# A change to a kernel

A Trainium2 kernel in Tile. Each change is traced through the code before it is run; then its result is given, and at the end why.

## The inputs

From the reference program:

~~~python
D_MODEL = 1024
BATCH = 1
SEQ = 256
DEPTH = 2
GRID_W = 64
CTX_LEN = 256
D_MIX = D_MODEL
POOL_WINDOWS = (2, 4, 8, 16)
POOL_GROUPS = len(POOL_WINDOWS)
POOL_WIDTH = D_MIX // 4
POOL_GC = POOL_WIDTH // POOL_GROUPS
HEAD_DIM = 64
N_HEADS = (D_MIX // 2) // HEAD_DIM
N_KV_HEADS = 2
GQA_GROUP = N_HEADS // N_KV_HEADS
ATTN_WIDTH = N_HEADS * HEAD_DIM
KV_WIDTH = N_KV_HEADS * HEAD_DIM
WINDOW = 128
BLOCK = 128
ROPE_BASE = 10000.0
FOUR_WIDTH = D_MIX - POOL_WIDTH - ATTN_WIDTH
FOUR_GROUPS = 4
FOUR_GC = FOUR_WIDTH // FOUR_GROUPS
POOL_OFF = 0
Q_OFF = POOL_OFF + POOL_WIDTH
K_OFF = Q_OFF + ATTN_WIDTH
V_OFF = K_OFF + KV_WIDTH
FOUR_OFF = V_OFF + KV_WIDTH
IN_WIDTH = FOUR_OFF + FOUR_WIDTH
N_EXPERT_GROUPS = 4
EXPERTS_PER_GROUP = 4
N_EXPERTS = N_EXPERT_GROUPS * EXPERTS_PER_GROUP
TOP_K_IN_GROUP = 2
D_EXPERT = D_MODEL // 2
EPS = 1e-6
NEG_INF = -1e30
kernel_name = "hybrid_pool_swa_fourier_hmoe_dit"
_drawn_inputs = setup_inputs
def setup_inputs(seed: int = 0) -> dict:
    key = jax.random.key(seed)
    ks = jax.random.split(key, 24)
    f32 = jnp.float32
    D = D_MODEL
    nrm = lambda k, shape, s: jax.random.normal(k, shape, f32) * s
    return {
        "x": nrm(ks[0], (BATCH, SEQ, D), 1.0),
        "c": nrm(ks[1], (BATCH, D), 1.0),
        "ctx": nrm(ks[2], (BATCH, CTX_LEN, D), 1.0),
        "c_ctx": nrm(ks[3], (D,), 1.0),
        "w_mod": nrm(ks[4], (DEPTH, D, 6 * D), 0.5 * D ** -0.5),
        "b_mod": nrm(ks[5], (DEPTH, 6 * D), 0.02),
        "norm1_g": 1.0 + nrm(ks[6], (DEPTH, D), 0.05),
        "w_in": nrm(ks[7], (DEPTH, D, IN_WIDTH), D ** -0.5),
        "q_norm_g": 1.0 + nrm(ks[8], (DEPTH, HEAD_DIM), 0.05),
        "k_norm_g": 1.0 + nrm(ks[9], (DEPTH, HEAD_DIM), 0.05),
        "attn_sink": nrm(ks[10], (DEPTH, N_HEADS), 0.5),
        "pool_w": nrm(ks[11], (DEPTH, POOL_GROUPS, POOL_GC, POOL_GC), POOL_GC ** -0.5),
        "pool_scale": 1.0 + nrm(ks[12], (DEPTH, POOL_WIDTH), 0.05),
        "four_w": nrm(ks[13], (DEPTH, FOUR_GROUPS, FOUR_GC, FOUR_GC), FOUR_GC ** -0.5),
        "w_out": nrm(ks[14], (DEPTH, D_MIX, D), D_MIX ** -0.5),
        "norm2_g": 1.0 + nrm(ks[15], (DEPTH, D), 0.05),
        "w_grp": nrm(ks[16], (DEPTH, D, N_EXPERT_GROUPS), D ** -0.5),
        "b_grp": nrm(ks[17], (DEPTH, N_EXPERT_GROUPS), 0.01),
        "w_rtr": nrm(ks[18], (DEPTH, D, N_EXPERTS), D ** -0.5),
        "b_rtr": nrm(ks[19], (DEPTH, N_EXPERTS), 0.01),
        "w_gate": nrm(ks[20], (DEPTH, N_EXPERTS, D, D_EXPERT), D ** -0.5),
        "w_up": nrm(ks[21], (DEPTH, N_EXPERTS, D, D_EXPERT), D ** -0.5),
        "w_down": nrm(ks[22], (DEPTH, N_EXPERTS, D_EXPERT, D), D_EXPERT ** -0.5),
    }
def setup_inputs(seed=0):
    import zlib
    import numpy as np
    out = dict(_drawn_inputs(seed))
    spreads = {}
    factors = {'norm1_g': 3.666,
     'q_norm_g': 8.0,
     'k_norm_g': 8.0,
     'attn_sink': 8.0,
     'pool_scale': 4.346,
     'b_grp': 64.0,
     'b_rtr': 36.299,
     'norm2_g': 3.112}
    for name, (base, spread) in spreads.items():
        noise = np.random.default_rng([zlib.crc32(name.encode()), seed]).standard_normal(out[name].shape)
        drawn = base * np.exp(spread * noise) if base else spread * noise
        out[name] = __import__('jax').numpy.asarray(drawn.astype(out[name].dtype))
    for name, factor in factors.items():
        out[name] = (out[name] * factor).astype(out[name].dtype)
    return out
~~~

## The kernel

This version passes the check below. Parts that the changes do not touch are left out, as marked.

~~~python
import itertools
import math
from contextlib import ExitStack
import numpy as np
import concourse.bacc as bacc
import concourse.bass as bass
import concourse.tile as tile
from concourse import mybir
from concourse.bass_utils import run_bass_kernel_spmd
F32 = mybir.dt.float32
F32R = mybir.dt.float32r
I32 = mybir.dt.int32
AF = mybir.ActivationFunctionType
ALU = mybir.AluOpType
AX = mybir.AxisListType
PSUM = bass.MemoryType.PSUM
P = 128
L = 2
D = 1024
KD = 8
N = 256
T = 512
DE = 512
EPS = 1e-6
NH = 8
SCALE = 0.125
BIGNEG = -8e30
CAP = {0: 96, 1: 64}
PAR_BMOD, PAR_NG, PAR_WR, PAR_BR, PAR_PSC = 0, 96, 128, 448, 488
PAR_W = 492
CO_ID, CO_U, CO_ONE, CO_TOK, CO_SLOT, CO_DESC = 0, 128, 256, 384, 896, 908
CO_W = 912
MC_COS, MC_SIN, MC_MASK, MC_POOL, MC_DFT, MC_CB = 0, 128, 256, 512, 1600, 2624
MC_W = 2880
BAND = 136
ML_G, ML_SINK, ML_PW, ML_FW = 0, 128, 136, 392
ML_W = 520
def build(tc, ctx, a, cap=CAP):
    nc = tc.nc
    V, S, G, PE = nc.vector, nc.scalar, nc.gpsimd, nc.tensor
    cst = ctx.enter_context(tc.tile_pool(name="cst", bufs=1))
    ring = ctx.enter_context(tc.tile_pool(name="ring", bufs=5))
    ps = ctx.enter_context(tc.tile_pool(name="ps", bufs=2, space=PSUM))
    dram = ctx.enter_context(tc.tile_pool(name="dram", bufs=1, space=bass.MemoryType.DRAM))
    h2d = dram.tile([T, D], F32, name="h2d")
    def acc():
        return ps.tile([P, 512], F32, tag="acc", name="acc", bufs=4)
    def aux():
        return ps.tile([P, 512], F32, tag="aux", name="aux", bufs=2)
    def tmp():
        return ps.tile([P, 512], F32, tag="tmp", name="tmp", bufs=2)
    def load(src):
        t = ring.tile([P, 4096], F32, tag="w", name="w")
        n = int(np.prod(src.shape[1:]))
        d = t[:, :n]
        if len(src.shape) == 3:
            d = d.rearrange("p (a b) -> p a b", a=src.shape[1])
        elif len(src.shape) == 4:
            d = d.rearrange("p (a b c) -> p a b c", a=src.shape[1], b=src.shape[2])
        nc.sync.dma_start(d, src)
        return d
    def split(hi, lo, x):
        return S.copy(hi, x), V.tensor_tensor(lo, x, hi.bitcast(F32), op=ALU.subtract)
    def load_split(src):
        return drain(load_split_parts(src))
    def load_split_parts(src, pinned=False):
        w = load(src)
        a_, b_ = w.shape[1], w.shape[2]
        parts = [ring.tile([P, 4096], F32R, tag="w", name="w" + x)[:, :a_ * b_].rearrange("p (a b) -> p a b", a=a_)
                 for x in "hl"]
        for i in range(a_):
            for x in split(parts[0][:, i], parts[1][:, i], w[:, i]):
                if pinned:
                    tc.keep_in_program_order(x)
            yield parts
    def product(out, lhs, rhs, start, stop):
        PE.matmul(out, lhs[0], rhs[0], start=start, stop=False, skip_group_check=True)
        PE.matmul(out, lhs[0], rhs[1], start=False, stop=False, skip_group_check=True)
        PE.matmul(out, lhs[1], rhs[0], start=False, stop=stop, skip_group_check=True)
    c2 = cst.tile([P, KD, 32], F32, name="c2")
    nc.sync.dma_start(c2, a["c2"])
    par = cst.tile([P, PAR_W], F32, name="par")
    nc.sync.dma_start(par, a["par"])
    co = cst.tile([P, CO_W], F32, name="co")
    nc.sync.dma_start(co, a["co"])
    xT = cst.tile([P, KD, T], F32, name="xT")
    for k in range(0, KD, 4):
        nc.sync.dma_start(xT[:, k:k + 4, :], a["xT"][:, k:k + 4, :])
    ident = co[:, CO_ID:CO_ID + P]
    upper = co[:, CO_U:CO_U + P]
    ones = co[:, CO_ONE:CO_ONE + P]
    tokid = co[:, CO_TOK:CO_TOK + T]
    slotid = co[:, CO_SLOT:CO_SLOT + 12]
    desc = co[:, CO_DESC:CO_DESC + 4]
    eps = cst.tile([P, 1], F32, name="eps")
    V.memset(eps, EPS)
    warm = cst.tile([P, 1], F32, name="warm")
    sc2 = c2
    S.activation(sc2, c2, AF.Silu)
    modT = [cst.tile([P, 48, 2], F32, name=f"modT{l}") for l in range(L)]
    s1 = [[cst.tile([P, KD, 2], F32, name=f"s{l}{i}") for i in range(2)] for l in range(L)]
    def transpose(out, in_):
        PE.transpose(out, in_, ident)
    def mod_stretch(l, st, pool, pinned=()):
# ... lines 105 to 115 left out
        ms = pool.tile([P, 512], F32, tag="ob", name="ms", bufs=1)
# ... lines 117 to 134 left out
    class Squares:
        def __init__(self, nt, pool, ps, tag="s512", bufs=4, ptag=None):
            self.nt, self.n, self.pool = nt, nt * P, pool
            self.tag, self.bufs = tag, bufs
            if ptag:
                t = pool.tile([P, 2, T], F32, tag=ptag, name="part", bufs=1)
                self.parts = [t[:, i] for i in range(2)]
            else:
                self.parts = [pool.tile([P, T], F32, tag="pT", name="part", bufs=2) for _ in range(2)]
            self.st = ps()
        def add(self, k):
# ... lines 146 to 149 left out
            sq = pool.tile([P, T], F32, tag=self.tag, name="sq", bufs=self.bufs)
# ... lines 151 to 154 left out
            else:
                self.parts.append(sq)
                self.column(k - 6)
        def column(self, i):
            for tt in range(self.nt):
                PE.matmul(self.st[:, tt:tt + 1], self.parts[i][:, tt * P:(tt + 1) * P], ones[:, 0:1],
                          start=(i == 0 and tt == 0), stop=(i == 3), skip_group_check=True)
        def rstd(self):
            self.column(2)
            self.column(3)
            rs = cst.tile([P, 4], F32, tag="rs", name="rs", bufs=2)
            S.activation(rs[:, :self.nt], self.st[:, :self.nt], AF.Sqrt, bias=eps, scale=1.0 / D)
            V.reciprocal(rs[:, :self.nt], rs[:, :self.nt])
            return rs
    def spread(out, x, pool, eng):
        for i in range(x.shape[1]):
            dg = pool.tile([P, P], F32, tag="dg", name="dg", bufs=2)
            eng.tensor_scalar(dg, ident, x[:, i:i + 1], None, op0=ALU.mult)
            PE.matmul(out[:, i * P:(i + 1) * P], ones, dg, start=True, stop=True)
    def norm_split(l, keep, pool, rb):
        parts = [keep.tile([P, KD, T], F32R, tag="h" + x, name="h" + x, bufs=1) for x in "hl"]
        sh = modT[l][:, 0:8, :]
        for k in range(KD):
            t = keep.tile([P, T], F32, tag="s512", name="hx", bufs=4)
# ... lines 179 to 186 left out
    def merge(main, *fillers):
        fill = itertools.chain(*fillers)
        out = None
        for out in main:
            next(fill, None)
        for _ in fill:
            pass
        return out
    def drain(g):
        out = None
        for out in g:
            pass
        return out
    def mixers(l, keep, pool, rb, w0, mods, box):
        nt = 4 if l == 0 else 2
        n = nt * P
        ml = pool.tile([P, ML_W], F32, name="ml")
        mc = pool.tile([P, MC_W], F32, name="mc")
        gq, gk = [ml[:, ML_G + i * 64:ML_G + (i + 1) * 64] for i in range(2)]
        sink = ml[:, ML_SINK:ML_SINK + 8]
        nsink = pool.tile([P, 8], F32, name="nsink")
        hgen = norm_split(l, keep, pool, rb)
        qa = [acc() for _ in range(nt)]
        ka = [aux() for _ in range(2)]
        for half in range(2):
# ... lines 212 to 214 left out
            for kk in range(4):
                k = half * 4 + kk
                h = next(hgen)
                for tt in range(4):
                    lhs = [x[:, k, tt * P:(tt + 1) * P] for x in h]
                    if tt < nt:
                        product(qa[tt], lhs, [x[:, kk, 0:512] for x in w], k == 0, k == KD - 1)
                    product(ka[tt // 2][:, (tt % 2) * 256:(tt % 2) * 256 + 256], lhs, [x[:, kk, 512:768] for x in w],
                            k == 0 and tt % 2 == 0, k == KD - 1)
                if half == 0:
                    nw = next(w1)
            w = nw
        pt = pool.tile([P, 6 * n], F32, tag="pt", name="pt", bufs=1)
# ... lines 228 to 235 left out
        vt = pool.tile([P, 4, P], F32, name="vt")
# ... lines 237 to 242 left out
        pf = pool.tile([P, nt, 512], F32, tag="pf", name="pf", bufs=1)
# ... lines 244 to 254 left out
        kT = pool.tile([P, 2, T], F32, name="kT")
        qT = pool.tile([P, 4, n], F32, tag="qT", name="qT", bufs=1)
        for tt in range(4):
            lo = 0 if tt < nt else 8
            nh = 10 - lo
            sq = pool.tile([P, 640], F32, tag="s640", name="sqk", bufs=2)
# ... lines 261 to 263 left out
            ss = pool.tile([P, 10], F32, tag="ss", name="ss", bufs=2)
            V.tensor_reduce(ss[:, :nh], sq[:, :nh * 64].rearrange("p (h c) -> p h c", c=64), axis=AX.X, op=ALU.add)
            S.activation(ss[:, :nh], ss[:, :nh], AF.Sqrt, bias=eps, scale=1.0 / 64)
            rq = pool.tile([P, 10], F32, tag="rq", name="rq", bufs=2)
# ... lines 268 to 270 left out
            kd = pool.tile([P, 2, 2, 64], F32, tag="kd", name="kd", bufs=1)
            if tt < 2:
# ... lines 273 to 275 left out
                t1 = pool.tile([P, 640], F32, tag="s640", name="t1", bufs=2)
# ... lines 277 to 279 left out
                t2 = pool.tile([P, 640], F32, tag="s640", name="t2", bufs=2)
# ... lines 281 to 289 left out
                qr = keep.tile([P, 512], F32, tag="s512", name="qr", bufs=4)
                V.tensor_tensor(qr, t1[:, 0:512], t2[:, 0:512], op=ALU.add)
            else:
# ... lines 293 to 295 left out
                if tt < nt:
                    qr = keep.tile([P, 512], F32, tag="s512", name="qr", bufs=4)
# ... lines 298 to 308 left out
        mix = [keep.tile([P, KD, T], F32R, tag="h" + x, name="m" + x, bufs=1) for x in "hl"]
        late = pool.tile([P, 6 * n], F32, tag="pt", name="late", bufs=1)
        def scores(tt, c):
# ... lines 312 to 327 left out
            for e in range(2):
                h = 2 * c + e
                pr = keep.tile([P, 512], F32, tag="s512", name="pr", bufs=4)
                S.activation(pr[:, :nk * P], sp[e][:, :nk * P], AF.Exp, bias=nm[:, h:h + 1], scale=SCALE,
                             accum_out=sums[:, h:h + 1])
                prs.append(pr)
            return prs
        def attend():
            todo = [(tt, c) for tt in range(nt) for c in range(4)]
            for tt in range(nt):
                soft[tt] = [pool.tile([P, 8], F32, tag=x, name=x, bufs=2) for x in ("sums", "nm", "mx")]
# ... lines 339 to 345 left out
            for i, (tt, c) in enumerate(todo):
# ... lines 347 to 353 left out
                for e in range(2):
# ... lines 355 to 357 left out
                    pT = keep.tile([P, 512], F32, tag="pT", name="pT", bufs=2)
                    if e:
                        S.copy(pT[:, :nk * P], t[:, :nk * P])
                    else:
                        V.tensor_copy(pT[:, :nk * P], t[:, :nk * P])
                    pTs.append(pT)
                yield
                if i + 2 < len(todo):
                    t2, c2_ = todo[i + 2]
                    if t2 not in soft:
                        soft[t2] = [pool.tile([P, 8], F32, tag=x, name=x, bufs=2) for x in ("sums", "nm", "mx")]
# ... lines 369 to 379 left out
                if c == 3:
                    sums, nm, mx = soft[tt]
                    es = pool.tile([P, 8], F32, tag="es", name="es", bufs=2)
# ... lines 383 to 385 left out
                    rd = pool.tile([P, 8], F32, tag="rd", name="rd", bufs=2)
                    V.reciprocal(rd, es)
                    obt = pool.tile([P, 512], F32, tag="ob", name="ob", bufs=1)
# ... lines 389 to 395 left out
        def back(tt, obt):
            t = tmp()
            for c in range(4):
                transpose(t[:, c * P:(c + 1) * P], obt[:, c * P:(c + 1) * P])
            split(mix[0][:, 2:6, tt * P:(tt + 1) * P], mix[1][:, 2:6, tt * P:(tt + 1) * P],
                  t.rearrange("p (h c) -> p h c", h=4))
# ... lines 402 to 452 left out
        def shift():
            t = pool.tile([P, 6 * n], F32, tag="pt", name="sh", bufs=1)
            box.append(t)
            for s in range(nt // 2):
                for i in range(2):
                    b = aux()
                    for c in range(4):
                        dg = pool.tile([P, P], F32, tag="dg", name="dg", bufs=2)
# ... lines 461 to 466 left out
        def project(half):
            w = load_split(a["w_out"][l, half])
            for d in range(KD):
                y = aux() if half == 0 else acc()
                for i, mk in enumerate(((0, 1, 6, 7), (2, 3, 4, 5))[half]):
                    product(y[:, :n], [x[:, i, d * P:(d + 1) * P] for x in w], [x[:, mk, :n] for x in mix],
                            i == 0, i == 3)
                for s in range(nt // 2):
                    V.scalar_tensor_tensor(xT[:, d, s * N:(s + 1) * N], y[:, s * N:(s + 1) * N],
                                           modT[l][:, 16 + d, s:s + 1], xT[:, d, s * N:(s + 1) * N],
                                           op0=ALU.mult, op1=ALU.add)
                yield d
        merge(attend(), mods[0], pooling(), fourier(), shift(), mods[1], project(0))
        yield from project(1)
    class Router:
        def __init__(self, l, nt, keep, pool, room):
            self.l, self.nt, self.keep = l, nt, keep
            n = nt * P
            wr = par[:, PAR_WR + l * 160:PAR_WR + (l + 1) * 160].rearrange("p (k c) -> p k c", k=KD)
            wb = wr[:, :, None, :].to_broadcast([P, KD, 2, 20])
            sh = modT[l][:, 24:32, :]
            t = pool.tile([P, 640], F32, tag="s640", name="ws", bufs=2)
# ... lines 489 to 494 left out
            self.cst = keep.tile([P, 2, 20], F32, name="cst")
# ... lines 496 to 501 left out
            self.xt = [(pool if l == 0 else keep).tile([P, nt, 512], F32, tag=("qT", "pf")[i] if l == 0 else "xt",
                                                       name="xt", bufs=1 if l == 0 else 2) for i in range(2)]
            self.sq = Squares(nt, keep, tmp)
            self.lp = tmp()
        def new(self, name, *shape):
            w = int(np.prod(shape))
            t = self.room[:, self.used:self.used + w]
            self.used += w
            if len(shape) == 2:
                t = t.rearrange("p (a b) -> p a b", a=shape[0])
            return t
        def scaled(self, k):
            xs = self.keep.tile([P, T], F32, tag="s512", name="xs", bufs=4)
            for s in range(self.nt // 2):
                sl = slice(s * N, (s + 1) * N)
                if s:
                    S.activation(xs[:, sl], xT[:, k, sl], AF.Copy, scale=s1[self.l][1][:, k, s:s + 1])
                else:
                    V.tensor_scalar(xs[:, sl], xT[:, k, sl], s1[self.l][1][:, k, s:s + 1], None, op0=ALU.mult)
            return xs
        def products(self, k, xs):
            for tt in range(self.nt):
                PE.matmul(self.lp[:, tt * 20:(tt + 1) * 20], xT[:, k, tt * P:(tt + 1) * P], self.ws[:, k, tt // 2, :],
                          start=(k == 0 and tt == 0), stop=(k == KD - 1), skip_group_check=True)
            t = acc()
            for tt in range(self.nt):
                transpose(t[:, tt * P:(tt + 1) * P], xs[:, tt * P:(tt + 1) * P])
            S.copy(self.xt[k // 4][:, :, (k % 4) * P:(k % 4 + 1) * P],
                   t[:, :self.nt * P].rearrange("p (t c) -> p t c", t=self.nt))
        def chunks(self, done):
            last = None
            for d in done:
                self.sq.add(d)
                xs = self.scaled(d)
                if last is not None:
                    self.products(d - 1, last)
                last = xs
            self.products(KD - 1, last)
        def h2(self, tt, i, rs, eng):
            x = self.xt[i][:, tt, :]
            sh = self.sh[:, tt // 2, i * 512:(i + 1) * 512]
            if eng is V:
                tc.keep_in_program_order(
                    V.scalar_tensor_tensor(x, x, rs[:, tt:tt + 1], sh, op0=ALU.mult, op1=ALU.add))
            else:
                S.activation(x, x, AF.Copy, scale=rs[:, tt:tt + 1])
                G.tensor_tensor(x, x, sh, op=ALU.add)
    def route(l, nt, rp, rt, rs, filler):
        W = 384 if l == 0 else 256
        n = nt * P
        new = rt.new
        def b4(x, m):
            return x[:, :, None].to_broadcast([P, nt, m])
# ... lines 555 to 560 left out
        for x in pieces[:npool]:
            rt.h2(*x, rs, G)
        dbc = desc[:, None, :].to_broadcast([P, nt, 4])
        def first_max(x, name):
            m = new(name + "m", nt)
            V.tensor_reduce(m, x, axis=AX.X, op=ALU.max)
            e = new(name + "e", nt, 4)
            V.tensor_tensor(e, x, b4(m, 4), op=ALU.is_equal)
            V.tensor_tensor(e, e, dbc, op=ALU.mult)
            w = new(name + "w", nt)
            V.tensor_reduce(w, e, axis=AX.X, op=ALU.max)
            oh = new(name + "o", nt, 4)
            V.tensor_tensor(oh, e, b4(w, 4), op=ALU.is_equal)
            return m, oh, w
        def softmax_z(x, m, name):
            d = new(name + "d", nt, 4)
            V.tensor_tensor(d, x, b4(m, 4), op=ALU.subtract)
            S.activation(d, d, AF.Exp)
            z = new(name + "z", nt)
            V.tensor_reduce(z, d, axis=AX.X, op=ALU.add)
            r = new(name + "r", nt)
            V.reciprocal(r, z)
            return d, r
# ... lines 584 to 595 left out
        M = [new(f"M{i}", nt, 16) for i in range(3)]
# ... lines 597 to 612 left out
        for x in pieces[npool:]:
            rt.h2(*x, rs, V)
        R = new("R", 2, nt)
        J = new("J", 2, nt)
# ... lines 617 to 621 left out
        vec = rp.tile([P, 4, nt], F32, name="vec")
        gs = vec[:, 0:2, :]
        V.scalar_tensor_tensor(gs, J, 64.0, R, op0=ALU.mult, op1=ALU.add)
        if l == 0:
# ... lines 626 to 639 left out
        t = new("e2t", nt, 4)
        V.tensor_tensor(t, el, o2, op=ALU.mult)
        pe2 = new("pe2", nt)
        V.tensor_reduce(pe2, t, axis=AX.X, op=ALU.add)
        V.tensor_tensor(pe2, pe2, rl, op=ALU.mult)
        den = new("den", nt)
        V.tensor_tensor(den, rl, pe2, op=ALU.add)
        rden = new("rden", nt)
        V.reciprocal(rden, den)
        V.tensor_tensor(rl, rl, pg, op=ALU.mult)
        V.tensor_tensor(pe2, pe2, pg, op=ALU.mult)
        V.tensor_tensor(vec[:, 2, :], rl, rden, op=ALU.mult)
        V.tensor_tensor(vec[:, 3, :], pe2, rden, op=ALU.mult)
        if l == 0:
            for tt, i in pieces:
                nc.scalar.dma_start(h2d[tt * P:(tt + 1) * P, i * 512:(i + 1) * 512], rt.xt[i][:, tt, :])
        wov = new("wov", 2, nt)
        V.tensor_tensor(wov, ov, vec[:, 2:4, :], op=ALU.mult)
        gov = rp.tile([P, nt, 16], F32, name="gov")
        V.tensor_tensor(gov, M[0], b4(wov[:, 0, :], 16), op=ALU.mult)
        V.tensor_tensor(M[1], M[1], b4(wov[:, 1, :], 16), op=ALU.mult)
        V.tensor_tensor(gov, gov, M[1], op=ALU.add)
        anyv = new("anyv", 1)
        V.tensor_reduce(anyv, ov, axis=AX.XY, op=ALU.add)
        ap_ = tmp()
        PE.matmul(ap_[:, 0:1], ones, anyv, start=True, stop=True)
        flag = rp.tile([P, 1], I32, name="flag")
        V.tensor_copy(flag, ap_[:, 0:1])
        fv = nc.values_load(flag[0:1, 0:1], min_val=0, max_val=4096,
                            skip_runtime_bounds_check_because="a count of at most 1024 pairs")
        return vec, gov, fv
    def parts(nt, xt, h2):
        for i in range(2):
            for tt in range(nt):
                hi = h2[0][:, tt, i * 512:(i + 1) * 512]
                S.copy(hi, xt[i][:, tt, :])
                (V, G)[tt % 2].tensor_tensor(h2[1][:, tt, i * 512:(i + 1) * 512], xt[i][:, tt, :], hi.bitcast(F32),
                                             op=ALU.subtract)
    def overflow(l, nt, h2, gov, fv, pool):
        with tc.If(fv > 0):
            for tt in range(nt):
                hm = pool.tile([P, D], F32, tag="xg", name="hm", bufs=3)
                if l == 0:
                    nc.sync.dma_start(hm, h2d[tt * P:(tt + 1) * P, :])
                else:
                    V.tensor_tensor(hm, h2[0][:, tt, :].bitcast(F32), h2[1][:, tt, :].bitcast(F32), op=ALU.add)
                hx = pool.tile([P, KD, P], F32, tag="ohx", name="hx", bufs=1)
                for i in range(2):
                    t = tmp()
                    for c in range(4):
                        transpose(t[:, c * P:(c + 1) * P], hm[:, (i * 4 + c) * P:(i * 4 + c + 1) * P])
                    V.tensor_copy(hx[:, i * 4:i * 4 + 4, :], t.rearrange("p (c t) -> p c t", c=4))
                for e in range(16):
                    q, j = divmod(e, 4)
                    up = []
                    for src in (a["wg"], a["wu"]):
                        g = acc()
                        for ch in range(4):
                            w = pool.tile([P, 2, DE], F32, tag="xg", name="ow", bufs=3)
                            nc.sync.dma_start(w, src[l, q, ch][:, :, j, :])
                            for kk in range(2):
                                k = ch * 2 + kk
                                PE.matmul(g, hx[:, k, :], w[:, kk, :], start=(k == 0), stop=(k == KD - 1))
                        up.append(g)
                    av = pool.tile([P, DE], F32, tag="sg", name="oa", bufs=3)
                    S.activation(av, up[0], AF.Silu)
                    V.tensor_tensor(av, av, up[1], op=ALU.mult)
                    t = tmp()
                    for f in range(4):
                        transpose(t[:, f * P:(f + 1) * P], av[:, f * P:(f + 1) * P])
                    at = pool.tile([P, 4, P], F32, tag="sg", name="oat", bufs=3)
                    V.tensor_copy(at, t.rearrange("p (f t) -> p f t", f=4))
                    for hf in range(2):
                        y = acc()
                        for c in range(2):
                            w = pool.tile([P, 2, DE], F32, tag="xg", name="ow", bufs=3)
                            nc.sync.dma_start(w, a["wd"][l, q, hf * 2 + c][:, :, j, :])
                            for ff in range(2):
                                f = c * 2 + ff
                                PE.matmul(y, at[:, f, :], w[:, ff, :], start=(f == 0), stop=(f == 3))
                        ya = pool.tile([P, 512], F32, tag="sg", name="ya", bufs=3)
                        V.tensor_scalar(ya, y, gov[:, tt, e:e + 1], None, op0=ALU.mult)
                        t = tmp()
                        for c in range(4):
                            transpose(t[:, c * P:(c + 1) * P], ya[:, c * P:(c + 1) * P])
                        for c in range(4):
                            k = hf * 4 + c
                            V.scalar_tensor_tensor(xT[:, k, tt * P:(tt + 1) * P], t[:, c * P:(c + 1) * P],
                                                   modT[l][:, 40 + k, tt // 2:tt // 2 + 1],
                                                   xT[:, k, tt * P:(tt + 1) * P], op0=ALU.mult, op1=ALU.add)
    def gather(l, nt, q, h2, vec, XT, pool, tags):
        W = XT.shape[2]
        sv = pool.tile([P, 2, nt], F32, tag="sv", name="sv", bufs=2)
        V.tensor_scalar(sv, vec[:, 0:2, :], float(1 - q * W), None, op0=ALU.add)
        OH = []
        for tt in range(nt):
            t = pool.tile([P, T], F32, tag=tags[0], name="sj", bufs=2)[:, :W]
            V.tensor_scalar(t, tokid[:, :W], sv[:, 0, tt:tt + 1], None, op0=ALU.is_equal)
            o = pool.tile([P, T], F32R, tag=tags[1], name="OH", bufs=4)[:, :W]
            V.scalar_tensor_tensor(o, tokid[:, :W], sv[:, 1, tt:tt + 1], t, op0=ALU.is_equal, op1=ALU.add)
            OH.append(o)
        for k in range(KD):
            y = tmp()
            i = 0
            for tt in range(nt):
                for x in h2:
                    PE.matmul(y[:, :W], x[:, tt, k * P:(k + 1) * P], OH[tt], start=(i == 0), stop=(i == 2 * nt - 1))
                    i += 1
            if k % 2:
                S.copy(XT[:, k, :], y[:, :W])
            else:
                V.tensor_copy(XT[:, k, :], y[:, :W])
        return XT
    def experts(l, nt, h2, vec, gov, fv, XT, xpool, pool, last):
        n = nt * P
        nst = 3 if l == 0 else 2
        W = nst * P
        def slots(q, look=l == 0):
            SS = pool.tile([P, nst, n], F32R, tag="SS", name="SS", bufs=2)
            sids = [slotid[:, q * nst + st:q * nst + st + 1] for st in range(nst)]
            xg = [fetch(sid) for sid in sids] if look else None
            for st, sid in enumerate(sids):
                t = pool.tile([P, n], F32, tag="sj", name="sj", bufs=2)
                V.tensor_scalar(t, bc[:, 0, :n], sid, None, op0=ALU.is_equal)
                V.scalar_tensor_tensor(SS[:, st, :], bc[:, 1, :n], sid, t, op0=ALU.is_equal, op1=ALU.add)
            return SS, xg
        def fetch(sid):
            ix = pool.tile([P, 1], F32, tag="ix", name="ix", bufs=2)
            t = pool.tile([P, 2, n], F32, tag="sk", name="sk", bufs=1)
            V.scalar_tensor_tensor(t, bc[:, 0:2, :n], sid, tokid[:, None, :n].to_broadcast([P, 2, n]),
                                   op0=ALU.is_equal, op1=ALU.mult, accum_out=ix)
            ii = pool.tile([P, 1], I32, tag="ii", name="ii", bufs=3)
            V.tensor_scalar(ii, ix, -1.0, 0.0, op0=ALU.add, op1=ALU.max)
            xg = pool.tile([P, D], F32, tag="xg", name="xg", bufs=3)
            G.indirect_dma_start(out=xg, out_offset=None, in_=h2d[:, :],
                                 in_offset=bass.IndirectOffsetOnAxis(ap=ii[:, :1], axis=0))
            return xg
        def turn(xg, XT):
            for i in range(2):
                for st in range(nst):
                    tp = tmp()
                    for c in range(4):
                        transpose(tp[:, c * P:(c + 1) * P], xg[st][:, (i * 4 + c) * P:(i * 4 + c + 1) * P])
                    d, s_ = XT[:, i * 4:i * 4 + 4, st * P:(st + 1) * P], tp.rearrange("p (c t) -> p c t", c=4)
                    if st % 2:
                        S.copy(d, s_)
                    else:
                        V.tensor_copy(d, s_)
                    yield
        def gates(q):
            gt = pool.tile([P, nst], F32, tag="gt", name="gt", bufs=2)
            for st in range(nst):
                sid = slotid[:, q * nst + st:q * nst + st + 1]
                t = pool.tile([P, 2, n], F32, tag="sk", name="sk", bufs=1)
                V.scalar_tensor_tensor(t, bc[:, 0:2, :n], sid, bc[:, 2:4, :n], op0=ALU.is_equal, op1=ALU.mult,
                                       accum_out=gt[:, st:st + 1])
            return gt
        def tiles(k, last_k, lhs, w, out):
            seq = []
            for pr in range(2):
                for e in range(2):
                    j = 2 * pr + e
                    seq.append((out[pr][e * 64:(e + 1) * 64, :], lhs[:, j * 64:(j + 1) * 64], w[:, j, :]))
            if nst == 3:
                b = [(out[2][32 * j:32 * j + 32, :], lhs[:, 256 + 32 * j:256 + 32 * j + 32], w[:, j, :])
                     for j in range(4)]
                seq = seq + b if k % 2 == 0 else b + seq
            for o, lh, r in seq:
                PE.matmul(o, lh, r, start=(k == 0), stop=last_k, skip_group_check=True)
        bc = pool.tile([P, 4, n], F32, name="bc")
        def rows(vs):
            for v in vs:
                bp = acc()
                spread(bp, vec[:, v, :], pool, V)
                S.copy(bc[:, v, :n], bp[:, :n])
        pending = []
        sq = []
        for q in range(4):
            ga = [acc() for _ in range(nst)]
            for ch in range(4):
                w = load(a["wg"][l, q, ch])
                for kk in range(2):
                    k = ch * 2 + kk
                    tiles(k, k == KD - 1, XT[:, k, :], w[:, kk], ga)
                if ch == 0:
                    while pending:
                        pending.pop()()
                if ch == 1 and q == 0:
                    rows(range(4))
                    SS, _ = slots(0, False)
            sg = []
            for st in range(nst):
                t = pool.tile([P, DE], F32, tag="sg", name="sg", bufs=3)
                S.activation(t, ga[st], AF.Silu)
                sg.append(t)
            ua = [acc() if i < nst - 2 else aux() for i in range(nst)]
            for ch in range(4):
                w = load(a["wu"][l, q, ch])
                for kk in range(2):
                    k = ch * 2 + kk
                    tiles(k, k == KD - 1, XT[:, k, :], w[:, kk], ua)
            gt = gates(q)
            turning = iter(())
            if q < 3:
                nSS, xg = slots(q + 1)
                XT = xpool.tile([P, KD, W], F32, tag="XT", name="XT", bufs=1)
                if l == 0:
                    turning = turn(xg, XT)
                else:
                    gather(l, nt, q + 1, h2, vec, XT, pool, ("sj", "OH"))
            next(turning, None)
            next(turning, None)
            aT = pool.tile([P, 4, W], F32, tag="aT", name="aT", bufs=1)
            for st in range(nst):
                V.scalar_tensor_tensor(sg[st], ua[st], gt[:, st:st + 1], sg[st], op0=ALU.mult, op1=ALU.mult)
                tp = tmp()
                for f in range(4):
                    transpose(tp[:, f * P:(f + 1) * P], sg[st][:, f * P:(f + 1) * P])
                V.tensor_copy(aT[:, :, st * P:(st + 1) * P], tp.rearrange("p (f t) -> p f t", f=4))
            def down(hf, between=None):
                da = [acc() if hf == 0 or i < nst - 2 else aux() for i in range(nst)]
                for c in range(2):
                    w = load(a["wd"][l, q, hf * 2 + c])
                    for ff in range(2):
                        f = c * 2 + ff
                        tiles(f, f == 3, aT[:, f, :], w[:, ff], da)
                        next(turning, None)
                    if between and c == 0:
                        between()
                return da
            def halves(da):
                oh = pool.tile([P, nst, 512], F32R, tag="oh", name="oh", bufs=2)
                ol = pool.tile([P, nst, 512], F32R, tag="ol", name="ol", bufs=2)
                for st in range(nst):
                    S.copy(oh[:, st, :], da[st])
                    V.tensor_tensor(ol[:, st, :], da[st], oh[:, st, :].bitcast(F32), op=ALU.subtract)
                return oh, ol
            def combine(hf, parts, q=q, SS=SS):
                for kk in range(4):
                    k = hf * 4 + kk
                    y = tmp()
                    i = 0
                    for st in range(nst):
                        for o in parts:
                            PE.matmul(y[:, :n], o[:, st, kk * P:(kk + 1) * P], SS[:, st, :], start=(i == 0),
                                      stop=(i == 2 * nst - 1))
                            i += 1
                    for s in range(nt // 2):
                        x = xT[:, k, s * N:(s + 1) * N]
                        g = modT[l][:, 40 + k, s:s + 1]
                        if (k + s) % 3 == 2:
                            t = pool.tile([P, N], F32, tag="yg", name="yg", bufs=2)
                            S.activation(t, y[:, s * N:(s + 1) * N], AF.Copy, scale=g)
                            G.tensor_tensor(x, x, t, op=ALU.add)
                        else:
                            V.scalar_tensor_tensor(x, y[:, s * N:(s + 1) * N], g, x, op0=ALU.mult, op1=ALU.add)
                    if not last and q == 3:
                        if k == 0:
                            tc.keep_in_program_order(S.activation(warm, eps, AF.Sqrt))
                            sq.append(Squares(4, pool, acc, "sq", 4, "sk"))
                        sq[0].add(k)
                    if last and q == 3:
                        nc.scalar.dma_start(a["out"][:, k, :], xT[:, k, 0:N])
            if not last and q == 3:
                w0 = load_split(a["w_qkv"][l + 1, 0])
            d0 = down(0)
            p0 = halves(d0)
            d1 = down(1, (lambda: combine(0, p0)) if q == 3 else None)
            if q < 3:
                combine(0, p0)
            p1 = halves(d1)
            if q == 3:
                combine(1, p1)
            else:
                pending.append(lambda c=combine, p=p1: c(1, p))
                SS = nSS
            if q == 1:
                overflow(l, nt, h2, gov, fv, pool)
        return None if last else (sq[0].rstd(), w0)
    def phase(name, side="left"):
        return tc.tile_pool(name=name, bufs=1, side=side, reuse_waits="tile")
    for l in range(L):
        nt = 4 if l == 0 else 2
        keep_stack = ExitStack()
        keep = keep_stack.enter_context(phase(f"mk{l}", "right"))
        with phase(f"mix{l}", "right") as pool:
            if l == 0:
                sq = Squares(4, keep, tmp)
                for k in range(KD):
                    sq.add(k)
                nxt = sq.rstd(), None
                drain(mod_stretch(0, 0, pool))
            rs, w0 = nxt
            rb = tmp()
            spread(rb, rs, pool, V)
            box = []
            done = mixers(l, keep, pool, rb, w0, [mod_stretch(l, 1, pool), mod_stretch(l, 2, pool)], box)
            next(done)
            rt = Router(l, nt, keep, pool, box[0])
            rt.chunks(itertools.chain([0], done))
            rp_stack = ExitStack()
            rp = rp_stack.enter_context(phase(f"rt{l}"))
            rs = rt.sq.rstd()
            if l == 0:
                filler = mod_stretch(1, 0, pool, (0, 4))
                next(filler)
                next(filler)
            else:
                filler = iter(())
            vec, gov, fv = route(l, nt, rp, rt, rs, filler)
            if l == 0:
                h2 = [keep.tile([P, nt, D], F32R, tag="h" + x, name="h2" + x, bufs=1) for x in "hl"]
                parts(nt, rt.xt, h2)
        with phase(f"xt{l}") as hp:
            if l:
                h2 = [hp.tile([P, nt, D], F32R, name="h2" + x) for x in "hl"]
                parts(nt, rt.xt, h2)
            XT = hp.tile([P, KD, 384 if l == 0 else 256], F32, tag="XT", name="XT", bufs=1)
            gather(l, nt, 0, h2, vec, XT, keep, ("pT", "s512"))
            keep_stack.close()
            with phase(f"ex{l}") as pool:
                nxt = experts(l, nt, None if l == 0 else h2, vec, gov, fv, XT, hp, pool, l == L - 1)
        rp_stack.close()
def constants():
    f = np.float32
    co = np.zeros((P, CO_W), f)
    co[:, CO_ID:CO_ID + P] = np.eye(P)
    co[:, CO_U:CO_U + P] = np.triu(np.ones((P, P)), 1)
    co[:, CO_ONE:CO_ONE + P] = 1.0
    co[:, CO_TOK:CO_TOK + T] = np.arange(1, T + 1)
    co[:, CO_SLOT:CO_SLOT + 12] = np.arange(12)[None, :] * P + np.arange(P)[:, None]
    co[:, CO_DESC:CO_DESC + 4] = [4, 3, 2, 1]
    mc = np.zeros((P, MC_W), f)
    tok = np.arange(N)
    inv = (f(1.0) / (f(10000.0) ** (np.arange(0, 32, 2, dtype=f) / f(32)))).astype(f)
    ar = (tok // 64).astype(f)[:, None] * inv
    ac = (tok % 64).astype(f)[:, None] * inv
    ang = np.concatenate([ar, ar, ac, ac], axis=-1)
    cos = np.cos(ang).astype(f)
    sin = np.sin(ang).astype(f) * np.repeat([-1, 1, -1, 1], 16).astype(f)
    pp = np.arange(P)
    for t in range(2):
        mc[:, MC_COS + t * 64:MC_COS + (t + 1) * 64] = cos[t * P:(t + 1) * P]
        mc[:, MC_SIN + t * 64:MC_SIN + (t + 1) * 64] = sin[t * P:(t + 1) * P]
    ok = [pp[None, :] <= pp[:, None], pp[None, :] >= pp[:, None]]
    for t in range(2):
        mc[:, MC_MASK + t * P:MC_MASK + (t + 1) * P] = np.where(ok[t], 0.0, BIGNEG)
    at = np.zeros((2, P, 4, N))
    for g, win in enumerate((2, 4, 8, 16)):
        lo = np.clip(tok - win // 2, 0, N - 1)
        hi = np.clip(tok + win // 2 - 1, 0, N - 1)
        m = ((tok[:, None] >= lo[None, :]) & (tok[:, None] <= hi[None, :])) / (hi - lo + 1.0)[None, :]
        at[:, :, g, :] = (m - np.eye(N)).reshape(2, P, N)
    at = np.stack([at[0, :, :, :BAND], at[1, :, :, N - BAND:]], 1)
    mc[:, MC_POOL:MC_POOL + 8 * BAND] = at.reshape(P, 8 * BAND)
    ph = 2 * np.pi * ((tok[:, None] * tok[None, :]) % N) / N
    df = np.concatenate([np.cos(ph), np.sin(ph)], axis=1) / 16.0
    mc[:, MC_DFT:MC_DFT + 1024] = df.reshape(2, P, 512).transpose(1, 0, 2).reshape(P, 1024)
    c64 = np.arange(64)
    ph = 2 * np.pi * ((c64[:, None] * c64[None, :]) % 64) / 64
# ... lines 1000 to 1003 left out
def kernel(x, c, ctx, c_ctx, w_mod, b_mod, norm1_g, w_in, q_norm_g, k_norm_g, attn_sink,
           pool_w, pool_scale, four_w, w_out, norm2_g, w_grp, b_grp, w_rtr, b_rtr,
           w_gate, w_up, w_down):
    A = lambda v: np.asarray(v)
    C = np.ascontiguousarray
    x, c, ctx, c_ctx = A(x), A(c), A(ctx), A(c_ctx)
    f = np.float32
    def rows(v):
        return v.reshape(v.shape[:-1] + (KD, P)).swapaxes(-1, -2)
    arrays = {}
    arrays["xT"] = C(np.concatenate([x[0], ctx[0]], 0).T.reshape(KD, P, T).transpose(1, 0, 2))
    c2 = np.concatenate([c, c_ctx[None], np.zeros((30, D), f)], 0)
    arrays["c2"] = C(c2.T.reshape(KD, P, 32).transpose(1, 0, 2))
# ... lines 1017 to 1022 left out
    for nm, w in (("wg", w_gate), ("wu", w_up)):
        arrays[nm] = C(A(w).reshape(L, 4, 4, 4, 2, P, DE).transpose(0, 1, 3, 5, 4, 2, 6))
    arrays["wd"] = C(A(w_down).reshape(L, 4, 4, 2, 2, P, 2, 512).transpose(0, 1, 6, 3, 5, 4, 2, 7)
                     .reshape(L, 4, 4, P, 2, 4, 512))
# ... lines 1027 to 1033 left out
    for l in range(L):
# ... lines 1035 to 1039 left out
        fw = A(four_w)[l].reshape(2, P, 64).transpose(1, 0, 2).reshape(P, 128)
        ml.append(np.concatenate([np.broadcast_to(g, (P, 128)),
                                  np.broadcast_to(A(attn_sink)[l][None], (P, 8)),
                                  pw.reshape(P, 256), fw], 1))
# ... lines 1044 to 1046 left out
    aps = {k: nc.dram_tensor(k, v.shape, mybir.dt.from_np(v.dtype), kind="ExternalInput").ap()
           for k, v in arrays.items()}
    aps["out"] = nc.dram_tensor("out", (P, KD, N), F32, kind="ExternalOutput").ap()
# ... lines 1050 to 1055 left out
~~~

## The check

Each version is built for the chip and then run in the instruction-level simulator with its race detector on. The run must end, and the outputs must be finite and agree with the reference within bounds. A version can fail by a data race, a semaphore race, a deadlock, NaN or inf, wrong values, a read of memory that it has not written, or a refusal by the build. The simulator fills memory that was never written with NaN and refuses most reads of bytes that still belong to an earlier tile. Tile gives a tile its slot at its first write; tiles of one tag take their slots in the order in which the code first writes them, while other ready work may be reordered; a deadlock over slots is found when the kernel is built.

## Change 1, to the kernel above

~~~diff
--- before.py
+++ after.py
@@ -25,6 +25,7 @@
 NH = 8
 SCALE = 0.125
 BIGNEG = -8e30
+EXTRA = 2
 CAP = {0: 96, 1: 64}
 PAR_BMOD, PAR_NG, PAR_WR, PAR_BR, PAR_PSC = 0, 96, 128, 448, 488
 PAR_W = 492
@@ -49,8 +50,13 @@
         return ps.tile([P, 512], F32, tag="aux", name="aux", bufs=2)
     def tmp():
         return ps.tile([P, 512], F32, tag="tmp", name="tmp", bufs=2)
+    spare = []
+    turns = itertools.count()
     def load(src):
-        t = ring.tile([P, 4096], F32, tag="w", name="w")
+        pool = ring
+        if spare and next(turns) % (5 + EXTRA) >= 5:
+            pool = spare[0]
+        t = pool.tile([P, 4096], F32, tag="w", name="w")
         n = int(np.prod(src.shape[1:]))
         d = t[:, :n]
         if len(src.shape) == 3:
@@ -676,14 +682,15 @@
                 (V, G)[tt % 2].tensor_tensor(h2[1][:, tt, i * 512:(i + 1) * 512], xt[i][:, tt, :], hi.bitcast(F32),
                                              op=ALU.subtract)
     def overflow(l, nt, h2, gov, fv, pool):
+        nst = 3 if l == 0 else 2
         with tc.If(fv > 0):
             for tt in range(nt):
-                hm = pool.tile([P, D], F32, tag="xg", name="hm", bufs=3)
+                hm = pool.tile([P, nst * 512], F32, tag="oh", name="hm", bufs=2)[:, :D]
                 if l == 0:
                     nc.sync.dma_start(hm, h2d[tt * P:(tt + 1) * P, :])
                 else:
                     V.tensor_tensor(hm, h2[0][:, tt, :].bitcast(F32), h2[1][:, tt, :].bitcast(F32), op=ALU.add)
-                hx = pool.tile([P, KD, P], F32, tag="ohx", name="hx", bufs=1)
+                hx = pool.tile([P, nst * 512], F32, tag="ol", name="hx", bufs=2)[:, :D].rearrange("p (k t) -> p k t", k=KD)
                 for i in range(2):
                     t = tmp()
                     for c in range(4):
@@ -695,7 +702,7 @@
                     for src in (a["wg"], a["wu"]):
                         g = acc()
                         for ch in range(4):
-                            w = pool.tile([P, 2, DE], F32, tag="xg", name="ow", bufs=3)
+                            w = pool.tile([P, nst, DE], F32, tag="oh", name="ow", bufs=2)[:, 0:2]
                             nc.sync.dma_start(w, src[l, q, ch][:, :, j, :])
                             for kk in range(2):
                                 k = ch * 2 + kk
@@ -712,7 +719,7 @@
                     for hf in range(2):
                         y = acc()
                         for c in range(2):
-                            w = pool.tile([P, 2, DE], F32, tag="xg", name="ow", bufs=3)
+                            w = pool.tile([P, nst, DE], F32, tag="oh", name="ow", bufs=2)[:, 0:2]
                             nc.sync.dma_start(w, a["wd"][l, q, hf * 2 + c][:, :, j, :])
                             for ff in range(2):
                                 f = c * 2 + ff
@@ -727,15 +734,15 @@
                             V.scalar_tensor_tensor(xT[:, k, tt * P:(tt + 1) * P], t[:, c * P:(c + 1) * P],
                                                    modT[l][:, 40 + k, tt // 2:tt // 2 + 1],
                                                    xT[:, k, tt * P:(tt + 1) * P], op0=ALU.mult, op1=ALU.add)
-    def gather(l, nt, q, h2, vec, XT, pool, tags):
+    def gather(nt, q, h2, vec, XT, pool, tags, width, bufs):
         W = XT.shape[2]
         sv = pool.tile([P, 2, nt], F32, tag="sv", name="sv", bufs=2)
         V.tensor_scalar(sv, vec[:, 0:2, :], float(1 - q * W), None, op0=ALU.add)
         OH = []
         for tt in range(nt):
-            t = pool.tile([P, T], F32, tag=tags[0], name="sj", bufs=2)[:, :W]
+            t = pool.tile([P, width], F32, tag=tags[0], name="sj", bufs=2)[:, :W]
             V.tensor_scalar(t, tokid[:, :W], sv[:, 0, tt:tt + 1], None, op0=ALU.is_equal)
-            o = pool.tile([P, T], F32R, tag=tags[1], name="OH", bufs=4)[:, :W]
+            o = pool.tile([P, width], F32R, tag=tags[1], name="OH", bufs=bufs)[:, :W]
             V.scalar_tensor_tensor(o, tokid[:, :W], sv[:, 1, tt:tt + 1], t, op0=ALU.is_equal, op1=ALU.add)
             OH.append(o)
         for k in range(KD):
@@ -824,6 +831,8 @@
                 if ch == 0:
                     while pending:
                         pending.pop()()
+                    if q == 2:
+                        overflow(l, nt, h2, gov, fv, pool)
                 if ch == 1 and q == 0:
                     rows(range(4))
                     SS, _ = slots(0, False)
@@ -846,7 +855,7 @@
                 if l == 0:
                     turning = turn(xg, XT)
                 else:
-                    gather(l, nt, q + 1, h2, vec, XT, pool, ("sj", "OH"))
+                    gather(nt, q + 1, h2, vec, XT, pool, ("sj", "OH"), n, nt)
             next(turning, None)
             next(turning, None)
             aT = pool.tile([P, 4, W], F32, tag="aT", name="aT", bufs=1)
@@ -913,8 +922,6 @@
             else:
                 pending.append(lambda c=combine, p=p1: c(1, p))
                 SS = nSS
-            if q == 1:
-                overflow(l, nt, h2, gov, fv, pool)
         return None if last else (sq[0].rstd(), w0)
     def phase(name, side="left"):
         return tc.tile_pool(name=name, bufs=1, side=side, reuse_waits="tile")
@@ -955,8 +962,11 @@
                 h2 = [hp.tile([P, nt, D], F32R, name="h2" + x) for x in "hl"]
                 parts(nt, rt.xt, h2)
             XT = hp.tile([P, KD, 384 if l == 0 else 256], F32, tag="XT", name="XT", bufs=1)
-            gather(l, nt, 0, h2, vec, XT, keep, ("pT", "s512"))
+            gather(nt, 0, h2, vec, XT, keep, ("pT", "s512"), T, 4)
             keep_stack.close()
+            if l == L - 1:
+                spare.append(ctx.enter_context(tc.tile_pool(name="spare", bufs=EXTRA, side="right",
+                                                           reuse_waits="tile")))
             with phase(f"ex{l}") as pool:
                 nxt = experts(l, nt, None if l == 0 else h2, vec, gov, fv, XT, hp, pool, l == L - 1)
         rp_stack.close()
~~~

### Trace

1. The diff in order.
 - `EXTRA = 2`: a new constant.
 - `load`: gains `spare` and `turns`; tag "w" may come from a second pool.
 - `overflow`: `hm` and `ow` move from tag "xg" to "oh"; `hx` moves from "ohx" to "ol", bufs 2; `nst` is computed locally.
 - `gather`: drops `l`, gains `width` and `bufs`, which size tags[0] and tags[1].
 - `experts`: the `overflow` call moves from the end of q=1 to q=2, ch=0, after the pops. The inner `gather` passes `n, nt`.
 - Main loop: the first `gather` passes `T, 4`; at l=1 a right-side pool "spare" of 2 slots opens after `keep_stack.close()`.

2. Names in `load`. `spare` is empty through all of layer 0, so `spare and next(turns)` short-circuits and `pool` stays `ring`. In layer 1 the append precedes `experts`. `load_split` there is behind `if not last and q == 3`, false for l=1, so only expert weights rotate. Calls 0 to 4 go to ring, 5 and 6 to spare, 7 to 11 to ring. Each q makes 4+4+4=12 loads, 48 in all; the last is turn 47, 47%7=5, in spare. Each tile is read only through the handle that `load` returned, so the alternation cannot mix data.

3. Could two "w" pools make a slot cycle? Each tile is written by one DMA and read only by the next few matmuls on PE. Turn 12 (spare) waits for turn 5's matmuls, turn 7 (ring) for turn 0's. All waits point backwards in code order, and so no cycle forms.

4. Does layer 1 fit? Bytes per partition, padded to 32:
 - cst: 1024 + 1984 + 3648 + 16384 + 32 + 32 + 768 + 256 + 64 = 24192.
 - ring: 5×16384 = 81920. rp: 32+128+32 = 192. hp: h2 2×8192, XT 8192, giving 24576. Running total 130880.
 - ex1: SS 4096, sj 2×1024, sk 2048, gt 64, bc 4096, dg 1024, sg 6144, aT 4096, oh 8192, ol 8192, yg 2048, sv 64, OH 2×1024. Sum 44160. Total 175040.
 - spare: 32768. Total 207808.

 The Trainium skill's SBUF page leaves about 208 KiB after descriptor scratch: about 5,000 bytes left. Could left-out lines hold a cst or rp tile that eats it? Layer 0 bounds that. Before the change: 24192 + 81920 + rp 352 + XT 12288 + ex0 (SS 12288, sj 4096, sk 4096, ix and ii 160, gt 64, bc 8192, dg 1024, sg 6144, aT 6144, oh 12288, ol 12288, xg 12288, yg 2048, sq 8192, ohx 4096 = 93408) = 212160. That was built, so hidden permanent tiles total at most about 700 bytes. Layer 1 fits, and layer 0 shrinks by 4096.

5. Pool nesting. At the append `mix1` has exited and `keep_stack` has just closed, so the right side is empty. hp and rp are on the left. The passing order already closes `keep` (right) while hp (left) stays open, so the sides nest separately. `ctx` closes spare last-in first-out, before ring and cst.

6. Does spare overwrite live bytes of `keep`? The layer-1 `parts` and first `gather` read `rt.xt` and OH from `keep`; these end before the close in code, not in time. The pool has `reuse_waits="tile"`, as `phase` has, so a DMA into those bytes waits for the earlier tiles' releases. None of spare's bytes is needed after the close.

7. `gather`. Layer 1 inner call: XT.shape[2]=256, width n=256, `[:, :W]` is the full tile. `slots` writes "sj" as [P, n], 1024 bytes, the same. OH holds nt=2 tiles, both alive until the 8×4 matmuls end; bufs=2 holds both. The next trip's first OH waits for the former trip's matmuls, which precede it by a whole q. The outer call keeps 512 and 4. Both call sites match the new nine-parameter signature.

8. Shapes in `overflow`. l=0: hm is [P,1536] cut to [P,1024]; hx the same, viewed as 8×128; ow is [P,3,512] cut to [P,2,512], matching `src[l, q, ch][:, :, j, :]`. l=1: 1024 and 2×512, whole tiles. All bytes read (`hm` 0 to 1023, `hx` all eight k, `w` kk 0 and 1) are written first by the DMA, the add or the copies. "oh" in `halves` is [P,nst,512] of 4-byte elements: equal size, so the slots do not grow.

9. Slots of "oh" and "ol" at the If. q=1's p0 is read by `combine(0, p0)`; p1 by the pending lambda. At q=2, ch=0, `pending.pop()()` runs first, then `overflow`. So both tiles of each tag have their last reader before the If in code. Inside, hm takes one slot, is transposed into hx, and 12 ow per expert rotate over two. Each ow is freed by two matmuls. Later, q=2's `halves` wait for the last ow. Had the call stayed at the end of q=1, p1 would still be held; the move answers that.

10. PSUM at the new position. For l=0, `ga` holds 3 of the 4 acc slots with k=0 and 1 already accumulated. `overflow` fills `up[0]` and `up[1]` through `acc()`, one slot free. Does that deadlock? up[1]'s first matmul needs up[0] released; its only reader is `S.activation(av, up[0], AF.Silu)`, which depends on up[0]'s eight matmuls and an "sg" slot, not on up[1]. It runs on ScalarE while PE waits. The "sg" slot is free: q=1's three sg tiles were transposed before, and q=2's come later in code. Then `V.tensor_tensor(av, av, up[1])` frees the slot for y, `V.tensor_scalar(ya, y, ...)` frees y for hf=1, and that one frees the next expert. The chain on one bank advances. For l=1 two slots are free.

11. The rest of "sg" inside: av is freed by its transposes, at by the last matmuls, ya by its transposes; with three slots each wait is on work already issued. tmp: `combine`'s y tiles are read before the If, and `turning` (6 yields) was exhausted in q=1 (2 + 8 nexts).

12. Does an interrupted `ga` group lose its partial sum? The skill's PSUM page says a first matmul clears written-bits over the whole 2 KiB bank of its output, on the quadrants it writes, and only that bank. Each acc tile [P,512] F32 is one bank, so g and y with start=True clear only their own. ga's k=2 matmul, start=False, finds its bits set and adds. ga carries `skip_group_check=True`.

13. Values. `overflow` adds to xT from h2d (l=0) or h2 in hp (l=1), both unchanged until then; gov and fv live in rp and registers. XT for q=2 was built from h2d or h2, not xT. The reads of xT into `sq` and the output DMA occur at q=3, after. Addition order alone changes. `h2` is None at l=0, but that branch takes h2d.

14. The change touches none of the lines left out (`route`, `mod_stretch`, parts of `Router`), which feed the changed places vec, gov and fv, among others.

15. Weighing: no fault was found. The riskiest new access is `up[1]` with a single free acc bank in layer 0, closed by `S.activation(av, up[0], AF.Silu)`, which needs only up[0]. Next is the space margin of about 5 KB, bounded by layer 0's former total. The forecast is a pass; the residue is how the scheduler handles the single free slot inside the If.

Verdict before the run: it passes the check (chance of passing: 85 in 100).

### Result

The version deadlocked.

~~~text
DeadlockException: Deadlock detected!
Tile acc_3181 (needed by I-3165, BassTileConditionalBlock from kernel.py::686) is waiting for a slot of tag 'acc' (without tag= or offset=, a tile's tag is its name) of pool 'ps' (bufs=4); only 3 of that tag's slots are held (by acc_3102, acc_3103, acc_3104), but this control-flow block can't start until as many are free as its body uses.
Tile w_8849 (needed by I-8850, InstDMACopy from kernel.py::66) is waiting for a slot of tag 'w' (without tag= or offset=, a tile's tag is its name) of pool 'ring' (bufs=5); all of that tag's slots are held by w_8665, w_8683, w_8701, w_8719, w_8819.
If the tiles on a line above must be live at the same time, raise bufs= for their tag or give some of them another tag.
  line 1060, in kernel: with tile.TileContext(nc) as tc, ExitStack() as es:
~~~

## Trying a fix

The conditional block `tc.If(fv > 0)` in `overflow` waits for 'acc' slots; acc_3102, acc_3103 and acc_3104 are likely layer 0's three `ga` tiles at q=2. The block starts only once all slots its body uses are free, and `up` alone holds two while one is free. The moved call sits after chunk 0 has written `ga`. Only the later `S.activation(t, ga[st], AF.Silu)` can release `ga`, and its "sg" tiles queue behind the body's "sg" tiles: a cycle. The w_8849 line follows, since the `ua` matmuls cannot take 'acc' and keep ring tiles. The block has to stand where no 'acc' tile is held, yet after the pending combine, which frees "oh" and "ol". The start of q=2, before `ga` is written, gives both and keeps the borrowed tags.

~~~diff
--- before.py
+++ after.py
@@ -823,4 +823,8 @@
         sq = []
         for q in range(4):
+            if q == 2:
+                while pending:
+                    pending.pop()()
+                overflow(l, nt, h2, gov, fv, pool)
             ga = [acc() for _ in range(nst)]
             for ch in range(4):
@@ -832,6 +836,4 @@
                     while pending:
                         pending.pop()()
-                    if q == 2:
-                        overflow(l, nt, h2, gov, fv, pool)
                 if ch == 1 and q == 0:
                     rows(range(4))
~~~

At the start of q=2 every earlier 'acc' tile has its last reader in `halves`, so all four slots can become free. Both "oh" and both "ol" tiles are released by `combine` before the block, and "sg" and 'tmp' by q=1's transposes and copies. Later tiles of these tags queue behind the block without holding anything it needs. The remaining risk is layer 1, whose ordering the deadlock hid. Chance of passing: 87 in 100.

The patched version passed the check.

The run confirms that the block starts and that layer 1 fits with `spare`; the patched version was not run on a chip. The patch cures the fault for the check. It gives up popping `combine(1, p1)` behind q=2's first gate chunk. The forecast's "every earlier 'acc' tile has its last reader in `halves`" is false: `S.activation(t, ga[st], AF.Silu)`, the `ua` multiply (in layer 0) and the copy of `bp` read others, all before q=2. Its account of 'tmp' is wrong too: the last 'tmp' tiles before the block are the `y` tiles of `combine(1, p1)`, which are freed by the instructions in `combine` that read `y`, not by q=1's transposes and copies.

## Why change 1 failed

The deciding rule is in the message: a control-flow block "can't start until as many are free as its body uses". The free bank beside `ga` cannot meet that, because `up` alone uses two tiles. Before the change the call stood at the end of q=1. There every earlier "acc" tile had its last reader before the block in code, so nothing the block waited for stood behind it.

On a chip. The build stops while the instructions are being ordered, so no program exists and nothing reaches a chip.

The trace in hindsight. Step 10 went wrong. It asked the right question, three banks held and one free, then closed it with `S.activation(av, up[0], AF.Silu)`, as if the body could start and recycle its one bank tile by tile. The printed code shows `with tc.If(fv > 0):` around the whole body, and such a block is scheduled as one unit with nothing interleaved. So its "acc" demand has to be met at entry.

Step 11 called the "sg" slots safe and step 10 noted that q=2's own "sg" tiles come later in code. That does leave "sg" free for the body, but neither step asked what those waiting tiles hold back: the release of `ga`. Step 15 then repeated step 10's closing argument. Step 9 rightly saw that `p1` had to be released before the block, but it weighed only "oh" and "ol" and called the move an answer. Recounted from the printed lines, the space sums in step 4 hold (207808 and 212160 bytes), and the spare pool also stands in the patched version.

To carry over. When a change moves a conditional block, count for each tag the slots held across its start against what the whole body uses. Then check that nothing which frees those slots has to wait for the block, as the "sg" tiles that release `ga` do here by queueing behind the body's tiles of that tag.
